# A change to a kernel

A Trainium2 kernel in Tile. Each change is traced through the code before it is run; then its result is given, and at the end why.

## The inputs

From the reference program:

~~~python
D_MODEL = 2048
BATCH = 1
SEQ = 256
DEPTH = 1
N_MIXERS = 3
N_MEM = 256
NORM_EPS = 1e-6
SSD_EXPAND = 2
SSD_INNER = SSD_EXPAND * D_MODEL
SSD_HEADDIM = 64
SSD_HEADS = SSD_INNER // SSD_HEADDIM
SSD_STATE = 128
SSD_GROUPS = 8
SSD_CONV = 4
SSD_CHUNK = 128
SSD_CONV_DIM = SSD_INNER + 2 * SSD_GROUPS * SSD_STATE
SSD_IN_DIM = SSD_INNER + SSD_CONV_DIM + 2 * SSD_HEADS
DT_MIN = 1e-3
DT_MAX = 1e-1
MLSTM_HEADS = 8
MLSTM_QK_DIM = D_MODEL // 2
MLSTM_V_DIM = D_MODEL
MLSTM_QK_HEAD = MLSTM_QK_DIM // MLSTM_HEADS
MLSTM_V_HEAD = MLSTM_V_DIM // MLSTM_HEADS
MLSTM_CHUNK = 128
MLSTM_IN_DIM = 2 * MLSTM_QK_DIM + 2 * MLSTM_V_DIM + 4 * MLSTM_HEADS
RG_WIDTH = D_MODEL
RG_BLOCKS = 8
RG_BLOCK_DIM = RG_WIDTH // RG_BLOCKS
RG_CONV = 4
RG_C = 8.0
RG_A_MIN = 0.9
RG_A_MAX = 0.999
XA_HEADS = 4
XA_HEAD_DIM = D_MODEL // XA_HEADS
FFN_DIM = 5632
FFN_CONV = 3
kernel_name = "bidir_hybrid_ssd_mlstm_rglru_trunk"
~~~

The reference program's inputs, by name, type and shape:

~~~text
x: float32 [1, 256, 2048]
mem: float32 [1, 256, 2048]
mem_norm: float32 [2048]
mix_norm: float32 [1, 2048]
xattn_norm: float32 [1, 2048]
xattn_wq: float32 [1, 2048, 2048]
xattn_wkv: float32 [1, 2048, 4096]
xattn_wo: float32 [1, 2048, 2048]
ffn_norm: float32 [1, 2048]
ffn_w_up: float32 [1, 2048, 11264]
ffn_conv_w: float32 [1, 3, 5632]
ffn_conv_b: float32 [1, 5632]
ffn_w_down: float32 [1, 5632, 2048]
ssd_w_in: float32 [1, 2048, 10368]
ssd_conv_w: float32 [1, 4, 6144]
ssd_conv_b: float32 [1, 6144]
ssd_dt_bias: float32 [1, 2, 64]
ssd_a_log: float32 [1, 2, 64]
ssd_d_skip: float32 [1, 64]
ssd_norm: float32 [1, 4096]
ssd_w_out: float32 [1, 4096, 2048]
mlstm_w_in: float32 [0, 2048, 6176]
mlstm_gate_bias: float32 [0, 4, 8]
mlstm_head_norm: float32 [0, 2048]
mlstm_w_out: float32 [0, 2048, 2048]
rglru_w_in: float32 [0, 2048, 4096]
rglru_conv_w: float32 [0, 4, 2048]
rglru_conv_b: float32 [0, 2048]
rglru_gate_w: float32 [0, 2, 8, 256, 512]
rglru_gate_b: float32 [0, 2, 8, 512]
rglru_lambda: float32 [0, 2, 2048]
rglru_w_out: float32 [0, 2048, 2048]
final_norm: float32 [2048]
~~~

## The kernel

This version passes the check below.

~~~python
from contextlib import ExitStack
import concourse.bass as bass
import concourse.tile as tile
from concourse import mybir
from concourse.masks import make_identity
from concourse._compat import with_exitstack
F32 = mybir.dt.float32
F32R = mybir.dt.float32r
AF = mybir.ActivationFunctionType
ALU = mybir.AluOpType
AX = mybir.AxisListType
P = 128
T = 256
D = 2048
INNER = 4096
GROUPS = 8
FFN = 5632
EPS = 1e-6
HEAD_SCALE = 512.0 ** -0.5
PARAM_WIDTHS = [
    ("g_mix", 16), ("g_xa", 16), ("g_ffn", 16), ("g_mem", 16), ("g_ssd", 32), ("dskip", 32),
    ("conv_w", 192), ("conv_b", 48), ("fconv_w", 132), ("fconv_b", 44), ("dt_bias", 1), ("a_log", 1),
]
PARAM_AT = {}
_at = 0
for _n, _w in PARAM_WIDTHS:
    PARAM_AT[_n] = _at
    _at += _w
NPARAM = _at
@with_exitstack
def kernel_body(
    ctx: ExitStack,
    tc: tile.TileContext,
    x: bass.AP,
    mem: bass.AP,
    params: bass.AP,
    final_norm: bass.AP,
    w_in: bass.AP,
    w_out: bass.AP,
    wq: bass.AP,
    wkv: bass.AP,
    wo: bass.AP,
    w_up: bass.AP,
    w_down: bass.AP,
    out: bass.AP,
):
    nc = tc.nc
    const = ctx.enter_context(tc.tile_pool(name="const", bufs=1))
    dram = ctx.enter_context(tc.tile_pool(name="dram", bufs=1, space=bass.MemoryType.DRAM))
    ring_raw = ctx.enter_context(tc.tile_pool(name="ring_raw", bufs=5))
    ring = ctx.enter_context(tc.tile_pool(name="ring", bufs=4))
    unit_pool = ctx.enter_context(tc.tile_pool(name="unit_pool", bufs=11))
    ps_g = ctx.enter_context(tc.tile_pool(name="ps_g", bufs=2, space=bass.MemoryType.PSUM))
    ps_m = ctx.enter_context(tc.tile_pool(name="ps_m", bufs=4, space=bass.MemoryType.PSUM))
    def sb(pool, shape, tag, dtype=F32, **kw):
        return pool.tile(shape, dtype, tag=tag, name=tag, **kw)
    def psum_g():
        return sb(ps_g, [P, 2, 512], "psg")
    def psum_m():
        return sb(ps_m, [P, 512], "psm")
    par = sb(const, [P, NPARAM], "par")
    nc.gpsimd.dma_start(out=par, in_=params)
    def pcol(name, i=0):
        c = PARAM_AT[name] + i
        return par[:, c:c + 1]
    ident = sb(const, [P, P], "ident")
    make_identity(nc, ident)
    ones = sb(const, [P, P], "ones")
    nc.gpsimd.memset(ones, 1.0)
    tri = sb(const, [P, 2, P], "tri")
    nc.gpsimd.memset(tri, 1.0)
    nc.gpsimd.affine_select(out=tri[:, 0, :], in_=tri[:, 0, :], compare_op=ALU.is_ge, fill=0.0,
                            base=0, pattern=[[1, P]], channel_multiplier=-1)
    nc.gpsimd.affine_select(out=tri[:, 1, :], in_=tri[:, 1, :], compare_op=ALU.is_ge, fill=0.0,
                            base=0, pattern=[[-1, P]], channel_multiplier=1)
    def new_unit():
        both = sb(unit_pool, [P, 4, 2, T], "unit", F32R)
        return both[:, :, 0, :], both[:, :, 1, :], both
    def split_scaled(unit, j, src, gcol):
        hi, lo, _ = unit
        nc.scalar.activation(out=hi[:, j, :], in_=src, func=AF.Identity, scale=gcol)
        nc.vector.scalar_tensor_tensor(out=lo[:, j, :], in0=src, scalar=gcol,
                                       in1=hi[:, j, :].bitcast(F32), op0=ALU.mult, op1=ALU.subtract)
    def split_plain(hi, lo, src):
        nc.scalar.copy(out=hi, in_=src)
        nc.vector.tensor_tensor(out=lo, in0=src, in1=hi.bitcast(F32), op=ALU.subtract)
    def load_raw(wv, k0, cols):
        width = sum(n for _, n in cols)
        kc = 1024 // width
        raw = sb(ring_raw, [P, kc, width], "raw")
        at = 0
        for c0, n in cols:
            nc.sync.dma_start(out=raw[:, :, at:at + n], in_=wv[:, k0:k0 + kc, c0:c0 + n])
            at += n
        return raw
    def load_weights(wv, k0, cols, raw=None):
        width = sum(n for _, n in cols)
        kc = 1024 // width
        if raw is None:
            raw = load_raw(wv, k0, cols)
        hi = sb(ring, [P, kc, width], "w_hi", F32R)
        lo = sb(ring, [P, kc, width], "w_lo", F32R)
        split_plain(hi, lo, raw)
        return hi, lo
    def kview(w):
        return w.rearrange("(kt p) n -> p kt n", p=P)
    def gemm_feat(units, wv, cols, k_first=0, first_raw=None):
        width = sum(n for _, n in cols)
        nft = width // P
        kc = 1024 // width
        nk = 4 * len(units)
        ps = psum_g()
        banks = [ps[:, b, :] for b in range((nft + 1) // 2)]
        for k0 in range(0, nk, kc):
            hi, lo = load_weights(wv, k_first + k0, cols, first_raw if k0 == 0 else None)
            for kk in range(kc):
                kt = k0 + kk
                uh = units[kt // 4][0][:, kt % 4, :]
                ul = units[kt // 4][1][:, kt % 4, :]
                for ft in range(nft):
                    dst = banks[ft // 2][:, (ft % 2) * T:(ft % 2 + 1) * T]
                    wh = hi[:, kk, ft * P:(ft + 1) * P]
                    wl = lo[:, kk, ft * P:(ft + 1) * P]
                    first = kt == 0 and ft % 2 == 0
                    last = kt == nk - 1 and (ft % 2 == 1 or ft == nft - 1)
                    nc.tensor.matmul(dst, wh, uh, start=first, stop=False, skip_group_check=True)
                    nc.tensor.matmul(dst, wh, ul, start=False, stop=False, skip_group_check=True)
                    nc.tensor.matmul(dst, wl, uh, start=False, stop=last, skip_group_check=True)
        return banks
    def gemm_feat_wide(units, wv, cols):
        nk = 4 * len(units)
        ps = psum_g()
        for k0 in range(0, nk, 4):
            hi, lo = load_weights(wv, k0, cols)
            for kk in range(4):
                kt = k0 + kk
                unit = units[kt // 4]
                for ft in range(2):
                    fs = slice(ft * P, (ft + 1) * P)
                    nc.tensor.matmul(ps[:, ft, :], hi[:, kk, fs], unit[2][:, kt % 4].rearrange("p s t -> p (s t)"),
                                     start=(kt == 0), stop=False, skip_group_check=True)
                    nc.tensor.matmul(ps[:, ft, :T], lo[:, kk, fs], unit[0][:, kt % 4, :], start=False,
                                     stop=(kt == nk - 1), skip_group_check=True)
        return ps
    def add_halves(dst, ps):
        nc.scalar.copy(out=dst, in_=ps[:, :, T:])
        nc.vector.tensor_tensor(out=dst, in0=ps[:, :, :T], in1=dst, op=ALU.add)
    def gemm_tok(units, wv, c0, k_first=0):
        nk = 4 * len(units)
        banks = [psum_m() for _ in range(2)]
        for k0 in range(0, nk, 2):
            hi, lo = load_weights(wv, k_first + k0, [(c0, 512)])
            order = [(0, 0), (0, 1), (1, 0), (1, 1)]
            if k0 == nk - 2:
                order = [(0, 0), (1, 0), (0, 1), (1, 1)]
            for kk, tt in order:
                kt = k0 + kk
                uh = units[kt // 4][0][:, kt % 4, tt * P:(tt + 1) * P]
                ul = units[kt // 4][1][:, kt % 4, tt * P:(tt + 1) * P]
                nc.tensor.matmul(banks[tt], uh, hi[:, kk, :], start=(kt == 0), stop=False)
                nc.tensor.matmul(banks[tt], uh, lo[:, kk, :], start=False, stop=False)
                nc.tensor.matmul(banks[tt], ul, hi[:, kk, :], start=False, stop=(kt == nk - 1))
        return banks
    def two(bank):
        return bank.rearrange("p (j t) -> p j t", t=T)
    def rows2(r):
        return r.unsqueeze(1).broadcast_to([P, 2, T])
    def add_square(pool, acc, src2, first):
        if first:
            nc.scalar.activation(out=acc, in_=src2, func=AF.Square)
        else:
            sq = sb(pool, [P, 2, T], "sq")
            nc.scalar.activation(out=sq, in_=src2, func=AF.Square)
            nc.vector.tensor_tensor(out=acc, in0=acc, in1=sq, op=ALU.add)
    def rsqrt_mean(pool, dst, total, n, tags=("rs_v", "rs_s")):
        shape = [dst.shape[0], dst.shape[1]]
        v = sb(pool, shape, tags[0])
        s = sb(pool, shape, tags[1])
        nc.vector.tensor_scalar(out=v, in0=total, scalar1=1.0 / n, scalar2=EPS, op0=ALU.mult, op1=ALU.add)
        nc.scalar.activation(out=s, in_=v, func=AF.Sqrt)
        nc.vector.reciprocal(out=dst, in_=s)
        nc.vector.tensor_tensor(out=v, in0=v, in1=dst, op=ALU.mult)
        nc.vector.tensor_tensor(out=v, in0=v, in1=s, op=ALU.add)
        nc.vector.tensor_scalar(out=v, in0=v, scalar1=0.5, scalar2=None, op0=ALU.mult)
        nc.vector.reciprocal(out=dst, in_=v)
    def inv_rms(pool, acc, dst, n, tags=("rs_v", "rs_s")):
        ps = psum_m()
        nc.tensor.matmul(ps[:, :T], ones, acc[:, 0, :], start=True, stop=False)
        nc.tensor.matmul(ps[:, :T], ones, acc[:, 1, :], start=False, stop=True)
        rsqrt_mean(pool, dst, ps[:, :T], n, tags)
    r_mix = sb(const, [P, T], "r_mix")
    r_ssd = sb(const, [P, T], "r_ssd")
    xT_d = sb(dram, [P, 16, T], "xT_d")
    cum_d = sb(dram, [2, P, P], "cum_d")
    ecum_d = sb(dram, [P, P], "ecum_d")
    w_in_v = kview(w_in)
    units_mix = [new_unit() for _ in range(4)]
    with tc.tile_pool(name="xin", bufs=1) as xin:
        xt = [sb(xin, [P, D], f"x{tt}") for tt in range(2)]
        dt_w = []
        for q4 in range(4):
            if q4 == 2:
                dt_w.append(load_raw(w_in_v, 0, [(10240, P)]))
            for tt in range(2):
                nc.sync.dma_start(out=xt[tt][:, q4 * 512:(q4 + 1) * 512],
                                    in_=x[tt * P:(tt + 1) * P, q4 * 512:(q4 + 1) * 512])
        ss = sb(xin, [P, 2, 4], "x_ss")
        for u in range(4):
            stage = sb(xin, [P, 4, T], "x_stage", bufs=2)
            for jj in range(2):
                ps = psum_m()
                for j in range(2):
                    kt = u * 4 + jj * 2 + j
                    for tt in range(2):
                        nc.tensor.transpose(out=ps[:, j * T + tt * P:j * T + (tt + 1) * P],
                                            in_=xt[tt][:, kt * P:(kt + 1) * P], identity=ident)
                for j in range(2):
                    split_scaled(units_mix[u], jj * 2 + j, two(ps)[:, j, :], pcol("g_mix", u * 4 + jj * 2 + j))
                nc.vector.tensor_copy(out=stage[:, jj * 2:jj * 2 + 2, :], in_=two(ps))
            nc.sync.dma_start(out=xT_d[:, u * 4:(u + 1) * 4, :], in_=stage)
        dt_bank = gemm_feat(units_mix, w_in_v, [(10240, P)], first_raw=dt_w[0])[0]
        for q4 in range(4):
            for tt in range(2):
                junk = sb(xin, [P, 512], "x_junk")
                nc.scalar.activation(out=junk, in_=xt[tt][:, q4 * 512:(q4 + 1) * 512], func=AF.Square,
                                     accum_out=ss[:, tt, q4:q4 + 1])
        tot = sb(xin, [P, 2], "x_tot")
        r_x = sb(xin, [P, 2], "r_x")
        nc.vector.tensor_reduce(out=tot, in_=ss, axis=AX.X, op=ALU.add)
        rsqrt_mean(xin, r_x, tot, D)
        ps = psum_m()
        for tt in range(2):
            rb = sb(xin, [P, P], "r_b", bufs=2)
            nc.vector.tensor_scalar(out=rb, in0=ones, scalar1=r_x[:, tt:tt + 1], scalar2=None, op0=ALU.mult)
            nc.tensor.matmul(ps[:, tt * P:(tt + 1) * P], rb, ident, start=(tt == 0), stop=(tt == 1), skip_group_check=True)
        nc.vector.tensor_copy(out=r_mix, in_=ps[:, :T])
    dt_tok = sb(const, [P, 2, P], "dt_tok")
    ldt_tok = sb(const, [P, 2, P], "ldt_tok")
    off_tok = sb(const, [P, 2, P], "off_tok")
    dx_tok = sb(const, [P, 2, 64], "dx_tok")
    units_y = []
    with tc.tile_pool(name="ssd", bufs=1) as ssd:
        acc_y = sb(ssd, [P, 2, T], "acc_y")
        room = [sb(ssd, [P, 8, T], "r"), sb(ssd, [P, 4, T], "t2", bufs=2)]
        pieces = [room[0][:, i, :] for i in range(8)] + [room[1][:, i, :] for i in range(4)]
        xr = pieces[0]
        nc.vector.tensor_tensor(out=xr, in0=dt_bank[:, :T], in1=r_mix, op=ALU.mult)
        nc.vector.tensor_scalar(out=xr, in0=xr, scalar1=pcol("dt_bias"), scalar2=None, op0=ALU.add)
        ex = pieces[1]
        nc.scalar.activation(out=ex, in_=xr, func=AF.Abs)
        nc.scalar.activation(out=ex, in_=ex, func=AF.Exp, scale=-1.0)
        w1 = pieces[2]
        nc.vector.tensor_scalar(out=w1, in0=ex, scalar1=1.0, scalar2=None, op0=ALU.add)
        lw = pieces[3]
        nc.scalar.activation(out=lw, in_=w1, func=AF.Ln)
        nc.vector.tensor_scalar(out=w1, in0=w1, scalar1=-1.0, scalar2=None, op0=ALU.add)
        eq = pieces[4]
        nc.vector.tensor_scalar(out=eq, in0=w1, scalar1=0.0, scalar2=None, op0=ALU.is_equal)
        nc.vector.tensor_tensor(out=w1, in0=w1, in1=eq, op=ALU.add)
        nc.vector.reciprocal(out=w1, in_=w1)
        nc.vector.tensor_tensor(out=lw, in0=lw, in1=w1, op=ALU.mult)
        nc.vector.tensor_tensor(out=lw, in0=lw, in1=eq, op=ALU.add)
        nc.vector.tensor_tensor(out=lw, in0=lw, in1=ex, op=ALU.mult)
        dtT = pieces[5]
        nc.vector.scalar_tensor_tensor(out=dtT, in0=xr, scalar=0.0, in1=lw, op0=ALU.max, op1=ALU.add)
        a_neg = sb(const, [P, 1], "a_neg")
        nc.scalar.activation(out=a_neg, in_=pcol("a_log"), func=AF.Exp)
        nc.vector.tensor_scalar(out=a_neg, in0=a_neg, scalar1=-1.0, scalar2=None, op0=ALU.mult)
        laT = pieces[6]
        nc.vector.tensor_scalar(out=laT, in0=dtT, scalar1=a_neg, scalar2=None, op0=ALU.mult)
        la_tok = pieces[7].rearrange("p (c l) -> p c l", l=P)
        for src, dst in ((dtT, dt_tok), (laT, la_tok)):
            ps = psum_m()
            for c in range(2):
                nc.tensor.transpose(out=ps[:, c * P:(c + 1) * P], in_=src[:, c * P:(c + 1) * P], identity=ident)
            nc.vector.tensor_copy(out=dst.rearrange("p c h -> p (c h)"), in_=ps[:, :T])
        cumT = pieces[8].rearrange("p (c l) -> p c l", l=P)
        for c in range(2):
            ps = psum_m()
            nc.tensor.matmul(ps[:, :T], la_tok[:, c, :], tri.rearrange("p d l -> p (d l)"), start=True, stop=True)
            nc.vector.tensor_copy(out=cumT[0:64, c, :], in_=ps[0:64, 0:P])
            nc.vector.tensor_copy(out=cumT[64:128, c, :], in_=ps[64:128, P:2 * P])
            nc.sync.dma_start(out=cum_d[c], in_=cumT[:, c, :])
        dec = pieces[9][:, :P]
        for c, end in ((0, P - 1), (1, 0)):
            rows = slice(c * 64, (c + 1) * 64)
            nc.vector.tensor_scalar(out=dec[rows], in0=cumT[rows, c, :], scalar1=cumT[rows, c, end:end + 1],
                                    scalar2=None, op0=ALU.subtract)
            nc.scalar.activation(out=dec[rows], in_=dec[rows], func=AF.Exp, scale=-1.0)
            nc.vector.tensor_tensor(out=dec[rows], in0=dec[rows], in1=dtT[rows, c * P:(c + 1) * P], op=ALU.mult)
        ps = psum_m()
        for c in range(2):
            nc.tensor.transpose(out=ps[:, c * P:(c + 1) * P], in_=cumT[:, c, :], identity=ident)
        nc.vector.tensor_scalar(out=ldt_tok, in0=dt_tok, scalar1=1e-37, scalar2=None, op0=ALU.max)
        nc.scalar.activation(out=ldt_tok, in_=ldt_tok, func=AF.Ln)
        nc.vector.tensor_tensor(out=off_tok.rearrange("p c h -> p (c h)"), in0=ldt_tok.rearrange("p c h -> p (c h)"),
                                in1=ps[:, :T], op=ALU.subtract)
        ecum = pieces[10][:, :P]
        for c in range(2):
            rows = slice((1 - c) * 64, (2 - c) * 64)
            nc.scalar.activation(out=ecum[rows], in_=cumT[rows, c, :], func=AF.Exp)
        nc.sync.dma_start(out=ecum_d, in_=ecum)
        ps = psum_m()
        nc.tensor.transpose(out=ps[:, :P], in_=dec, identity=ident)
        nc.vector.tensor_copy(out=dx_tok.rearrange("p c h -> p (c h)"), in_=ps[:, :P])
        def conv_silu(banks, f0s, dst):
            for b, bank in enumerate(banks):
                s = sb(ssd, [P, 2, T], "cv_s", bufs=2)
                nc.vector.tensor_tensor(out=s, in0=two(bank), in1=rows2(r_mix), op=ALU.mult)
                a = dst[:, 2 * b:2 * b + 2, :]
                for j in range(2):
                    f = f0s[2 * b + j]
                    w = lambda t: pcol("conv_w", f * 4 + t)
                    nc.scalar.activation(out=a[:, j, :], in_=s[:, j, :], func=AF.Identity, scale=w(2), bias=pcol("conv_b", f))
                    for tap, off in ((0, 2), (1, 1)):
                        nc.vector.scalar_tensor_tensor(out=a[:, j, off:], in0=s[:, j, :T - off], scalar=w(tap),
                                                       in1=a[:, j, off:], op0=ALU.mult, op1=ALU.add)
                    nc.vector.scalar_tensor_tensor(out=a[:, j, :T - 1], in0=s[:, j, 1:], scalar=w(3),
                                                   in1=a[:, j, :T - 1], op0=ALU.mult, op1=ALU.add)
                nc.scalar.activation(out=a, in_=a, func=AF.Silu)
        def project(g):
            xs = sb(ssd, [P, 4, T], "xs", bufs=2)
            conv_silu(gemm_feat(units_mix, w_in_v, [(INNER + g * 512, 512)]), [g * 4 + j for j in range(4)], xs)
            bc = sb(ssd, [P, 2, T], "bc", bufs=2)
            conv_silu(gemm_feat(units_mix, w_in_v, [(2 * INNER + g * P, P), (2 * INNER + 1024 + g * P, P)]),
                      [32 + g, 40 + g], bc)
            return xs, bc
        def project_z(g):
            sz = sb(ssd, [P, 4, T], "sz")
            for b, bank in enumerate(gemm_feat(units_mix, w_in_v, [(g * 512, 512)])):
                nc.vector.tensor_tensor(out=sz[:, 2 * b:2 * b + 2, :], in0=two(bank), in1=rows2(r_mix), op=ALU.mult)
                nc.scalar.activation(out=sz[:, 2 * b:2 * b + 2, :], in_=sz[:, 2 * b:2 * b + 2, :], func=AF.Silu)
            return sz
        ecum_v = ecum_d.rearrange("(d g j q) l -> g q d j l", d=2, g=GROUPS, q=2)
        cum_v = cum_d.rearrange("c (d g h) l -> c g d h l", d=2, g=GROUPS)
        def scan_group(g, xs, bc, sz):
            hs = slice(g * 8, (g + 1) * 8)
            er = sb(ssd, [P, 2, 4, P], "er")
            for q in range(2):
                for d in range(2):
                    nc.sync.dma_start(out=er[q * 64:(q + 1) * 64, d], in_=ecum_v[g, q, d].partition_broadcast(64))
            xs_tok = sb(ssd, [P, 2, 512], "xs_tok")
            xsd = sb(ssd, [P, 2, 512], "xsd")
            for c in range(2):
                ps = psum_m()
                for j in range(4):
                    nc.tensor.transpose(out=ps[:, j * P:(j + 1) * P], in_=xs[:, j, c * P:(c + 1) * P], identity=ident)
                nc.scalar.copy(out=xs_tok[:, c, :], in_=ps)
                nc.vector.tensor_tensor(out=xsd[:, c, :].rearrange("p (h f) -> p h f", f=64),
                                        in0=ps.rearrange("p (h f) -> p h f", f=64),
                                        in1=dx_tok[:, c, hs].unsqueeze(2).broadcast_to([P, 8, 64]), op=ALU.mult)
            b_tok = sb(ssd, [P, 2, P], "b_tok")
            ps = psum_m()
            for c in range(2):
                nc.tensor.transpose(out=ps[:, c * P:(c + 1) * P], in_=bc[:, 0, c * P:(c + 1) * P], identity=ident)
            nc.scalar.copy(out=b_tok.rearrange("p c n -> p (c n)"), in_=ps[:, :T])
            st = sb(ssd, [P, 2, 512], "st")
            for c in range(2):
                ps = psum_m()
                nc.tensor.matmul(ps, b_tok[:, c, :], xsd[:, c, :], start=True, stop=True)
                nc.scalar.copy(out=st[:, c, :], in_=ps)
            for c in range(2):
                cl = slice(c * P, (c + 1) * P)
                r = sb(ssd, [P, 2, 8, P], "r")
                nc.sync.dma_start(out=r, in_=cum_v[c, g].partition_broadcast(P))
                ps_cb = psum_m()
                nc.tensor.matmul(ps_cb[:, :P], bc[:, 0, cl], bc[:, 1, cl], start=True, stop=True)
                cb = sb(ssd, [P, 2, P], "cb")
                nc.vector.tensor_tensor(out=cb, in0=ps_cb[:, :P].unsqueeze(1).broadcast_to([P, 2, P]), in1=tri, op=ALU.mult)
                for h in range(8):
                    for d in range(2):
                        hd = d * 64 + g * 8 + h
                        nc.vector.tensor_scalar(out=r[:, d, h, :], in0=r[:, d, h, :], scalar1=off_tok[:, c, hd:hd + 1],
                                                scalar2=ldt_tok[:, c, hd:hd + 1], op0=ALU.add, op1=ALU.min)
                t2 = sb(ssd, [P, 8, P], "t2", bufs=2)
                for d in range(2):
                    nc.scalar.activation(out=r[:, d], in_=r[:, d], func=AF.Exp)
                for d in range(2):
                    nc.vector.tensor_tensor(out=r[:, d], in0=r[:, d],
                                            in1=cb[:, d:d + 1, :].broadcast_to([P, 8, P]), op=ALU.mult)
                nc.vector.tensor_tensor(out=t2, in0=r[:, 0], in1=r[:, 1], op=ALU.add)
                ps_o = psum_m()
                for j in range(4):
                    nc.tensor.matmul(ps_o[:, j * P:(j + 1) * P], st[:, 1 - c, j * P:(j + 1) * P], bc[:, 1, cl],
                                     start=(j == 0), stop=(j == 3), skip_group_check=True)
                ps_y = psum_m()
                for h in range(8):
                    dst = ps_y[(h % 2) * 64:(h % 2 + 1) * 64, (h // 2) * P:(h // 2 + 1) * P]
                    nc.tensor.matmul(dst, xs_tok[:, c, h * 64:(h + 1) * 64], t2[:, h, :],
                                     start=(h < 2), stop=(h >= 6), skip_group_check=True)
                for j in range(4):
                    nc.vector.scalar_tensor_tensor(out=xs[:, j, cl], in0=xs[:, j, cl], scalar=pcol("dskip", g * 4 + j),
                                                   in1=ps_y[:, j * P:(j + 1) * P], op0=ALU.mult, op1=ALU.add)
                yo = er[:, 1 - c]
                nc.vector.tensor_tensor(out=yo, in0=ps_o.rearrange("p (j l) -> p j l", l=P), in1=yo, op=ALU.mult)
                nc.vector.tensor_tensor(out=xs[:, :, cl], in0=xs[:, :, cl], in1=yo, op=ALU.add)
            unit = new_unit()
            for b in range(2):
                bs = slice(2 * b, 2 * b + 2)
                nc.vector.tensor_tensor(out=xs[:, bs, :], in0=xs[:, bs, :], in1=sz[:, bs, :], op=ALU.mult)
                add_square(ssd, acc_y, xs[:, bs, :], g == 0 and b == 0)
                for j in range(2 * b, 2 * b + 2):
                    split_scaled(unit, j, xs[:, j, :], pcol("g_ssd", g * 4 + j))
            units_y.append(unit)
        nxt = project(0)
        for g in range(GROUPS):
            cur = nxt
            if g + 1 < GROUPS:
                nxt = project(g + 1)
            sz = project_z(g)
            scan_group(g, *cur, sz)
        inv_rms(ssd, acc_y, r_ssd, INNER, ("cb", "b_tok"))
    def residual_units(pool, hT, units, wv, u, gname, acc_t, r=None, wide=True):
        unit = new_unit()
        banks = None if wide else gemm_feat(units, wv, [(u * 512, 512)])
        for b in range(2):
            hv = hT[:, u * 4 + 2 * b:u * 4 + 2 * b + 2, :]
            if wide:
                ps = gemm_feat_wide(units, wv, [(u * 512 + b * 256, 256)])
                if r is None:
                    nc.vector.tensor_tensor(out=hv, in0=ps[:, :, T:], in1=hv, op=ALU.add)
                    nc.vector.tensor_tensor(out=hv, in0=ps[:, :, :T], in1=hv, op=ALU.add)
                else:
                    t = sb(pool, [P, 2, T], "res_t", bufs=2)
                    add_halves(t, ps)
                    nc.vector.tensor_tensor(out=t, in0=t, in1=rows2(r), op=ALU.mult)
            else:
                t = sb(pool, [P, 2, T], "res_t", bufs=2)
                nc.vector.tensor_tensor(out=t, in0=two(banks[b]), in1=rows2(r), op=ALU.mult)
            if r is not None:
                nc.vector.tensor_tensor(out=hv, in0=t, in1=hv, op=ALU.add)
            add_square(pool, acc_t, hv, u == 0 and b == 0)
            for j in range(2 * b, 2 * b + 2):
                split_scaled(unit, j, hT[:, u * 4 + j, :], pcol(gname, u * 4 + j))
        return unit
    units_mem = [new_unit() for _ in range(4)]
    with tc.tile_pool(name="memp", bufs=1) as memp:
        mt = []
        for tt in range(2):
            m = sb(memp, [P, D], f"mem{tt}")
            nc.sync.dma_start(out=m, in_=mem[tt * P:(tt + 1) * P, :])
            ss = sb(memp, [P, 4], f"mss{tt}")
            for q4 in range(4):
                junk = sb(memp, [P, 512], "junk")
                nc.scalar.activation(out=junk, in_=m[:, q4 * 512:(q4 + 1) * 512], func=AF.Square,
                                     accum_out=ss[:, q4:q4 + 1])
            rs = sb(memp, [P, 1], f"mrs{tt}")
            tot = sb(memp, [P, 1], f"mtot{tt}")
            nc.vector.tensor_reduce(out=tot, in_=ss, axis=AX.X, op=ALU.add)
            rsqrt_mean(memp, rs, tot, D)
            nc.vector.tensor_scalar(out=m, in0=m, scalar1=rs, scalar2=None, op0=ALU.mult)
            mt.append(m)
        for u in range(4):
            for jj in range(2):
                ps = psum_m()
                for j in range(2):
                    kt = u * 4 + jj * 2 + j
                    for tt in range(2):
                        nc.tensor.transpose(out=ps[:, j * T + tt * P:j * T + (tt + 1) * P],
                                            in_=mt[tt][:, kt * P:(kt + 1) * P], identity=ident)
                for j in range(2):
                    split_scaled(units_mem[u], jj * 2 + j, two(ps)[:, j, :], pcol("g_mem", u * 4 + jj * 2 + j))
    with tc.tile_pool(name="res", bufs=1) as res:
        hT = sb(res, [P, 16, T], "hT")
        r_xa = sb(res, [P, T], "r_xa")
        r_ffn = sb(res, [P, T], "r_ffn")
        nc.sync.dma_start(out=hT, in_=xT_d)
        with tc.tile_pool(name="att", bufs=1) as att:
            w_out_v = kview(w_out)
            units_xa = []
            acc_h = sb(att, [P, 2, T], "acc_h")
            for u in range(4):
                units_xa.append(residual_units(att, hT, units_y, w_out_v, u, "g_xa", acc_h, r_ssd, wide=u >= 2))
            inv_rms(att, acc_h, r_xa, D)
            wkv_v = kview(wkv)
            wq_v = kview(wq)
            units_o = []
            r_col = sb(att, [P, 2], "r_col")
            ps = psum_m()
            for tt in range(2):
                nc.tensor.transpose(out=ps[:, tt * P:(tt + 1) * P], in_=r_xa[:, tt * P:(tt + 1) * P], identity=ident)
            nc.vector.tensor_scalar(out=r_col.unsqueeze(2), in0=ps[:, :T].rearrange("p (c l) -> p c l", l=P)[:, :, 0:1],
                                    scalar1=HEAD_SCALE, scalar2=None, op0=ALU.mult)
            def pair(tag, shape):
                return (sb(att, shape, tag + "_hi", F32R), sb(att, shape, tag + "_lo", F32R))
            def split_banks(dst, banks):
                for b, bank in enumerate(banks):
                    split_plain(dst[0][:, 2 * b:2 * b + 2, :], dst[1][:, 2 * b:2 * b + 2, :], two(bank))
                return dst
            def split_wide(dst, units, wv, c0):
                for b in range(2):
                    t = sb(att, [P, 2, T], "res_t", bufs=2)
                    add_halves(t, gemm_feat_wide(units, wv, [(c0 + b * 256, 256)]))
                    split_plain(dst[0][:, 2 * b:2 * b + 2, :], dst[1][:, 2 * b:2 * b + 2, :], t)
                return dst
            def query(hd):
                return split_wide(pair("q", [P, 4, T]), units_xa, wq_v, hd * 512)
            def key(hd):
                return split_wide(pair("k", [P, 4, T]), units_mem, wkv_v, hd * 512)
            def value(hd):
                v = pair("v", [P, 2, 512])
                for tt, bank in enumerate(gemm_tok(units_mem, wkv_v, D + hd * 512)):
                    split_plain(v[0][:, tt, :], v[1][:, tt, :], bank)
                return v
            def three(out_ap, lhsT, rhs, first, last):
                nc.tensor.matmul(out_ap, lhsT[0], rhs[0], start=first, stop=False, skip_group_check=True)
                nc.tensor.matmul(out_ap, lhsT[0], rhs[1], start=False, stop=False, skip_group_check=True)
                nc.tensor.matmul(out_ap, lhsT[1], rhs[0], start=False, stop=last, skip_group_check=True)
            def weights_of(hd, q, k):
                ps = psum_m()
                for tt in range(2):
                    for j in range(4):
                        three(two(ps)[:, tt, :], [a[:, j, tt * P:(tt + 1) * P] for a in q], [a[:, j, :] for a in k],
                              tt == 0 and j == 0, tt == 1 and j == 3)
                mx = sb(att, [P, 2], "mx")
                nc.vector.tensor_reduce(out=mx, in_=two(ps), axis=AX.X, op=ALU.max)
                nc.vector.scalar_tensor_tensor(out=mx, in0=mx, scalar=-1.0, in1=r_col, op0=ALU.mult, op1=ALU.mult)
                p_t = sb(att, [P, 2, T], "p_t")
                sm = sb(att, [P, 2], "sm")
                for tt in range(2):
                    nc.scalar.activation(out=p_t[:, tt, :], in_=two(ps)[:, tt, :], func=AF.Exp, scale=r_col[:, tt:tt + 1],
                                         bias=mx[:, tt:tt + 1], accum_out=sm[:, tt:tt + 1])
                nc.vector.reciprocal(out=sm, in_=sm)
                for tt in range(2):
                    nc.vector.tensor_scalar(out=p_t[:, tt, :], in0=p_t[:, tt, :], scalar1=sm[:, tt:tt + 1],
                                            scalar2=None, op0=ALU.mult)
                return p_t
            def attend(hd, p_t, v):
                ps = psum_m()
                for mm in range(2):
                    for tt in range(2):
                        nc.tensor.transpose(out=ps[:, mm * T + tt * P:mm * T + (tt + 1) * P],
                                            in_=p_t[:, tt, mm * P:(mm + 1) * P], identity=ident)
                pT = pair("pT", [P, 2, T])
                split_plain(pT[0], pT[1], two(ps))
                banks = []
                for b in range(2):
                    ps = psum_m()
                    for j in range(2):
                        c0 = (2 * b + j) * P
                        for mm in range(2):
                            three(two(ps)[:, j, :], [a[:, mm, c0:c0 + P] for a in v], [a[:, mm, :] for a in pT],
                                  j == 0 and mm == 0, j == 1 and mm == 1)
                    banks.append(ps)
                units_o.append(split_banks(new_unit(), banks))
            q, k, v = query(0), key(0), value(0)
            for hd in range(4):
                p_t = weights_of(hd, q, k)
                if hd < 3:
                    q = query(hd + 1)
                attend(hd, p_t, v)
                if hd < 3:
                    k, v = key(hd + 1), value(hd + 1)
            wo_v = kview(wo)
            units_ffn = []
            acc_f = sb(att, [P, 2, T], "acc_h")
            for u in range(4):
                units_ffn.append(residual_units(att, hT, units_o, wo_v, u, "g_ffn", acc_f))
            inv_rms(att, acc_f, r_ffn, D)
        with tc.tile_pool(name="ffn", bufs=1) as ffn:
            h_tok = sb(ffn, [P, 2, D], "h_tok")
            fn_bc = sb(ffn, [P, D], "fn_bc")
            nc.sync.dma_start(out=fn_bc, in_=final_norm.partition_broadcast(P))
            w_up_v = kview(w_up)
            w_down_v = kview(w_down)
            def ffn_unit(i):
                sg = sb(ffn, [P, 4, T], "sg")
                for b in range(2):
                    s = sb(ffn, [P, 2, T], "f_s", bufs=2)
                    add_halves(s, gemm_feat_wide(units_ffn, w_up_v, [(i * 512 + b * 256, 256)]))
                    nc.vector.tensor_tensor(out=s, in0=s, in1=rows2(r_ffn), op=ALU.mult)
                    a = sb(ffn, [P, 2, T], "f_a")
                    for j in range(2):
                        f = i * 4 + 2 * b + j
                        w = lambda t: pcol("fconv_w", f * 3 + t)
                        nc.scalar.activation(out=a[:, j, :], in_=s[:, j, :], func=AF.Identity, scale=w(1),
                                             bias=pcol("fconv_b", f))
                        nc.vector.scalar_tensor_tensor(out=a[:, j, 1:], in0=s[:, j, :T - 1], scalar=w(0),
                                                       in1=a[:, j, 1:], op0=ALU.mult, op1=ALU.add)
                        nc.vector.scalar_tensor_tensor(out=a[:, j, :T - 1], in0=s[:, j, 1:], scalar=w(2),
                                                       in1=a[:, j, :T - 1], op0=ALU.mult, op1=ALU.add)
                    nc.scalar.activation(out=sg[:, 2 * b:2 * b + 2, :], in_=a, func=AF.Silu)
                unit = new_unit()
                for b in range(2):
                    bs = slice(2 * b, 2 * b + 2)
                    s = sb(ffn, [P, 2, T], "f_s", bufs=2)
                    add_halves(s, gemm_feat_wide(units_ffn, w_up_v, [(FFN + i * 512 + b * 256, 256)]))
                    nc.vector.tensor_tensor(out=s, in0=s, in1=rows2(r_ffn), op=ALU.mult)
                    nc.vector.tensor_tensor(out=s, in0=s, in1=sg[:, bs, :], op=ALU.mult)
                    split_plain(unit[0][:, bs, :], unit[1][:, bs, :], s)
                return unit
            def to_tokens():
                for tt in range(2):
                    for q4 in range(4):
                        ps = psum_m()
                        for j in range(4):
                            nc.tensor.transpose(out=ps[:, j * P:(j + 1) * P],
                                                in_=hT[:, q4 * 4 + j, tt * P:(tt + 1) * P], identity=ident)
                        nc.scalar.copy(out=h_tok[:, tt, q4 * 512:(q4 + 1) * 512], in_=ps)
            units_h = []
            for i in range(6):
                units_h.append(ffn_unit(i))
                if i == 0:
                    to_tokens()
            for n in range(4):
                for tt, bank in enumerate(gemm_tok(units_h, w_down_v, n * 512)):
                    hv = h_tok[:, tt, n * 512:(n + 1) * 512]
                    nc.vector.tensor_tensor(out=hv, in0=bank, in1=hv, op=ALU.add)
            units_h = [ffn_unit(i) for i in range(6, 11)]
            fss = sb(ffn, [P, 2, 4], "fss")
            warm = sb(ffn, [P, 1], "warm")
            nc.vector.tensor_tensor(out=warm, in0=units_h[-1][1][:, 3, 0:1].bitcast(F32),
                                    in1=units_h[-1][1][:, 3, 0:1].bitcast(F32), op=ALU.mult)
            nc.scalar.activation(out=warm, in_=warm, func=AF.Sqrt)
            for n in range(4):
                ns = slice(n * 512, (n + 1) * 512)
                for tt, bank in enumerate(gemm_tok(units_h, w_down_v, n * 512, k_first=24)):
                    hv = h_tok[:, tt, ns]
                    nc.vector.tensor_tensor(out=hv, in0=bank, in1=hv, op=ALU.add)
                    junk = sb(ffn, [P, 512], "f_junk")
                    nc.scalar.activation(out=junk, in_=hv, func=AF.Square, accum_out=fss[:, tt, n:n + 1])
                    if n < 3:
                        nc.vector.tensor_tensor(out=hv, in0=hv, in1=fn_bc[:, ns], op=ALU.mult)
            for tt in range(2):
                frs = sb(ffn, [P, 1], f"frs{tt}")
                ftot = sb(ffn, [P, 1], f"ftot{tt}")
                nc.vector.tensor_reduce(out=ftot, in_=fss[:, tt, :], axis=AX.X, op=ALU.add)
                rsqrt_mean(ffn, frs, ftot, D, (f"rs_v{tt}", f"rs_s{tt}"))
                for n in range(4):
                    ns = slice(n * 512, (n + 1) * 512)
                    hv = h_tok[:, tt, ns]
                    if n == 3:
                        nc.vector.scalar_tensor_tensor(out=hv, in0=hv, scalar=frs, in1=fn_bc[:, ns],
                                                       op0=ALU.mult, op1=ALU.mult)
                    elif n == 1:
                        nc.scalar.activation(out=hv, in_=hv, func=AF.Copy, scale=frs)
                    else:
                        nc.vector.tensor_scalar(out=hv, in0=hv, scalar1=frs, scalar2=None, op0=ALU.mult)
                    nc.sync.dma_start(out=out[tt * P:(tt + 1) * P, ns], in_=hv)
def kernel(**inputs):
    import numpy as _np
    import concourse.bacc as _bacc
    import concourse.tile as _tile
    from concourse import mybir as _mybir
    from concourse.bass_utils import run_bass_kernel_spmd as _run
    def cols(a):
        return _np.asarray(a).reshape(-1, P).T
    def taps(a):
        a = _np.asarray(a)
        return a.reshape(a.shape[0], -1, P).transpose(2, 1, 0).reshape(P, -1)
    dskip = _np.broadcast_to(_np.asarray(inputs["ssd_d_skip"][0]).reshape(64, 1), (64, 64))
    params = _np.ascontiguousarray(_np.concatenate([
        cols(inputs["mix_norm"][0]), cols(inputs["xattn_norm"][0]), cols(inputs["ffn_norm"][0]),
        cols(inputs["mem_norm"]), cols(inputs["ssd_norm"][0]), cols(dskip),
        taps(inputs["ssd_conv_w"][0]), cols(inputs["ssd_conv_b"][0]),
        taps(inputs["ffn_conv_w"][0]), cols(inputs["ffn_conv_b"][0]),
        cols(inputs["ssd_dt_bias"][0]), cols(inputs["ssd_a_log"][0])], axis=1))
    feeds = [
        ("x", inputs["x"][0]), ("mem", inputs["mem"][0]), ("params", params),
        ("final_norm", inputs["final_norm"]), ("w_in", inputs["ssd_w_in"][0]), ("w_out", inputs["ssd_w_out"][0]),
        ("wq", inputs["xattn_wq"][0]), ("wkv", inputs["xattn_wkv"][0]), ("wo", inputs["xattn_wo"][0]),
        ("w_up", inputs["ffn_w_up"][0]), ("w_down", inputs["ffn_w_down"][0]),
    ]
    nc = _bacc.Bacc("TRN2", target_bir_lowering=False, num_devices=1)
    arrays, args = {}, []
    for name, a in feeds:
        a = _np.ascontiguousarray(a)
        arrays[f"in_{name}_dram"] = a
        args.append(nc.dram_tensor(f"in_{name}_dram", a.shape, _mybir.dt.from_np(a.dtype), kind="ExternalInput").ap())
    args.append(nc.dram_tensor("out_0_dram", (T, D), _mybir.dt.float32, kind="ExternalOutput").ap())
    with _tile.TileContext(nc, schedule_with_timeline_sim=True) as tc:
        kernel_body(tc, *args)
    r = _run(nc, [arrays], core_ids=[0])
    return r.results[0]["out_0_dram"].reshape(1, T, D)
~~~

## The check

Each version is built for the chip and then run in the instruction-level simulator with its race detector on. The run must end, and the outputs must be finite and agree with the reference within bounds. A version can fail by a data race, a semaphore race, a deadlock, NaN or inf, wrong values, a read of memory that it has not written, or a refusal by the build. The simulator fills memory that was never written with NaN and refuses most reads of bytes that still belong to an earlier tile. Tile gives a tile its slot at its first write; tiles of one tag take their slots in the order in which the code first writes them, while other ready work may be reordered; a deadlock over slots is found when the kernel is built.

## Change 1, to the kernel above

~~~diff
--- before.py
+++ after.py
@@ -1,4 +1,4 @@
-from contextlib import ExitStack
+from contextlib import ExitStack, nullcontext
 import concourse.bass as bass
 import concourse.tile as tile
 from concourse import mybir
@@ -93,14 +93,18 @@
             nc.sync.dma_start(out=raw[:, :, at:at + n], in_=wv[:, k0:k0 + kc, c0:c0 + n])
             at += n
         return raw
+    ahead = [0]
+    def urgent():
+        return tc.high_priority(offset=ahead[0]) if ahead[0] else nullcontext()
     def load_weights(wv, k0, cols, raw=None):
         width = sum(n for _, n in cols)
         kc = 1024 // width
-        if raw is None:
-            raw = load_raw(wv, k0, cols)
-        hi = sb(ring, [P, kc, width], "w_hi", F32R)
-        lo = sb(ring, [P, kc, width], "w_lo", F32R)
-        split_plain(hi, lo, raw)
+        with urgent():
+            if raw is None:
+                raw = load_raw(wv, k0, cols)
+            hi = sb(ring, [P, kc, width], "w_hi", F32R)
+            lo = sb(ring, [P, kc, width], "w_lo", F32R)
+            split_plain(hi, lo, raw)
         return hi, lo
     def kview(w):
         return w.rearrange("(kt p) n -> p kt n", p=P)
@@ -143,8 +147,9 @@
                                      stop=(kt == nk - 1), skip_group_check=True)
         return ps
     def add_halves(dst, ps):
-        nc.scalar.copy(out=dst, in_=ps[:, :, T:])
-        nc.vector.tensor_tensor(out=dst, in0=ps[:, :, :T], in1=dst, op=ALU.add)
+        with urgent():
+            nc.scalar.copy(out=dst, in_=ps[:, :, T:])
+            nc.vector.tensor_tensor(out=dst, in0=ps[:, :, :T], in1=dst, op=ALU.add)
     def gemm_tok(units, wv, c0, k_first=0):
         nk = 4 * len(units)
         banks = [psum_m() for _ in range(2)]
@@ -235,8 +240,7 @@
             nc.tensor.matmul(ps[:, tt * P:(tt + 1) * P], rb, ident, start=(tt == 0), stop=(tt == 1), skip_group_check=True)
         nc.vector.tensor_copy(out=r_mix, in_=ps[:, :T])
     dt_tok = sb(const, [P, 2, P], "dt_tok")
-    ldt_tok = sb(const, [P, 2, P], "ldt_tok")
-    off_tok = sb(const, [P, 2, P], "off_tok")
+    ncum_tok = sb(const, [P, 2, P], "ncum_tok")
     dx_tok = sb(const, [P, 2, 64], "dx_tok")
     units_y = []
     with tc.tile_pool(name="ssd", bufs=1) as ssd:
@@ -291,10 +295,8 @@
         ps = psum_m()
         for c in range(2):
             nc.tensor.transpose(out=ps[:, c * P:(c + 1) * P], in_=cumT[:, c, :], identity=ident)
-        nc.vector.tensor_scalar(out=ldt_tok, in0=dt_tok, scalar1=1e-37, scalar2=None, op0=ALU.max)
-        nc.scalar.activation(out=ldt_tok, in_=ldt_tok, func=AF.Ln)
-        nc.vector.tensor_tensor(out=off_tok.rearrange("p c h -> p (c h)"), in0=ldt_tok.rearrange("p c h -> p (c h)"),
-                                in1=ps[:, :T], op=ALU.subtract)
+        nc.vector.tensor_scalar(out=ncum_tok.rearrange("p c h -> p (c h)"), in0=ps[:, :T], scalar1=-1.0,
+                                scalar2=None, op0=ALU.mult)
         ecum = pieces[10][:, :P]
         for c in range(2):
             rows = slice((1 - c) * 64, (2 - c) * 64)
@@ -327,9 +329,11 @@
             return xs, bc
         def project_z(g):
             sz = sb(ssd, [P, 4, T], "sz")
-            for b, bank in enumerate(gemm_feat(units_mix, w_in_v, [(g * 512, 512)])):
-                nc.vector.tensor_tensor(out=sz[:, 2 * b:2 * b + 2, :], in0=two(bank), in1=rows2(r_mix), op=ALU.mult)
-                nc.scalar.activation(out=sz[:, 2 * b:2 * b + 2, :], in_=sz[:, 2 * b:2 * b + 2, :], func=AF.Silu)
+            for b in range(2):
+                sv = sz[:, 2 * b:2 * b + 2, :]
+                add_halves(sv, gemm_feat_wide(units_mix, w_in_v, [(g * 512 + b * 256, 256)]))
+                nc.vector.tensor_tensor(out=sv, in0=sv, in1=rows2(r_mix), op=ALU.mult)
+                nc.scalar.activation(out=sv, in_=sv, func=AF.Silu)
             return sz
         ecum_v = ecum_d.rearrange("(d g j q) l -> g q d j l", d=2, g=GROUPS, q=2)
         cum_v = cum_d.rearrange("c (d g h) l -> c g d h l", d=2, g=GROUPS)
@@ -367,18 +371,20 @@
                 nc.tensor.matmul(ps_cb[:, :P], bc[:, 0, cl], bc[:, 1, cl], start=True, stop=True)
                 cb = sb(ssd, [P, 2, P], "cb")
                 nc.vector.tensor_tensor(out=cb, in0=ps_cb[:, :P].unsqueeze(1).broadcast_to([P, 2, P]), in1=tri, op=ALU.mult)
+                t1 = r[:, 0]
+                t2 = sb(ssd, [P, 8, P], "t2", bufs=2)
                 for h in range(8):
-                    for d in range(2):
-                        hd = d * 64 + g * 8 + h
-                        nc.vector.tensor_scalar(out=r[:, d, h, :], in0=r[:, d, h, :], scalar1=off_tok[:, c, hd:hd + 1],
-                                                scalar2=ldt_tok[:, c, hd:hd + 1], op0=ALU.add, op1=ALU.min)
-                t2 = sb(ssd, [P, 8, P], "t2", bufs=2)
-                for d in range(2):
-                    nc.scalar.activation(out=r[:, d], in_=r[:, d], func=AF.Exp)
-                for d in range(2):
-                    nc.vector.tensor_tensor(out=r[:, d], in0=r[:, d],
-                                            in1=cb[:, d:d + 1, :].broadcast_to([P, 8, P]), op=ALU.mult)
-                nc.vector.tensor_tensor(out=t2, in0=r[:, 0], in1=r[:, 1], op=ALU.add)
+                    hf, hb = g * 8 + h, 64 + g * 8 + h
+                    nc.scalar.activation(out=t1[:, h, :], in_=t1[:, h, :], func=AF.Identity, bias=ncum_tok[:, c, hf:hf + 1])
+                    nc.vector.scalar_tensor_tensor(out=t1[:, h, :], in0=r[:, 1, h, :], scalar=ncum_tok[:, c, hb:hb + 1],
+                                                   in1=t1[:, h, :], op0=ALU.add, op1=ALU.min)
+                nc.scalar.activation(out=t1, in_=t1, func=AF.Exp)
+                for h in range(8):
+                    hf, hb = g * 8 + h, 64 + g * 8 + h
+                    nc.scalar.activation(out=t2[:, h, :], in_=cb[:, 1, :], func=AF.Copy, scale=dt_tok[:, c, hb:hb + 1])
+                    nc.vector.scalar_tensor_tensor(out=t2[:, h, :], in0=cb[:, 0, :], scalar=dt_tok[:, c, hf:hf + 1],
+                                                   in1=t2[:, h, :], op0=ALU.mult, op1=ALU.add)
+                nc.vector.tensor_tensor(out=t2, in0=t2, in1=t1, op=ALU.mult)
                 ps_o = psum_m()
                 for j in range(4):
                     nc.tensor.matmul(ps_o[:, j * P:(j + 1) * P], st[:, 1 - c, j * P:(j + 1) * P], bc[:, 1, cl],
@@ -403,12 +409,14 @@
                     split_scaled(unit, j, xs[:, j, :], pcol("g_ssd", g * 4 + j))
             units_y.append(unit)
         nxt = project(0)
+        ahead[0] = 500
         for g in range(GROUPS):
             cur = nxt
             if g + 1 < GROUPS:
                 nxt = project(g + 1)
             sz = project_z(g)
             scan_group(g, *cur, sz)
+        ahead[0] = 0
         inv_rms(ssd, acc_y, r_ssd, INNER, ("cb", "b_tok"))
     def residual_units(pool, hT, units, wv, u, gname, acc_t, r=None, wide=True):
         unit = new_unit()
~~~

### Trace

1. The diff, in order.
- The import gains `nullcontext`.
- `ahead`/`urgent()` are added. `load_weights` (tags `raw`, `w_hi`, `w_lo`) and `add_halves` run under `urgent()`.
- `ldt_tok` and `off_tok` ([P,2,P] each) leave `const`, and one `ncum_tok` of that shape arrives.
- The Ln block becomes a `tensor_scalar` by -1 from PSUM into `ncum_tok`.
- `project_z` turns from `gemm_feat` into two `gemm_feat_wide` calls plus `add_halves` into `sz`.
- The scan weights are rebuilt: `t1 = r[:, 0]`, an earlier `t2`, biases from `ncum_tok`, scales from `dt_tok`.
- `ahead[0] = 500` is set after `project(0)` and 0 after the group loop.

2. `urgent()` at the ends of its range. While `ahead[0]` is 0 it returns `nullcontext()`, so the dt GEMM, `project(0)` and everything from `inv_rms` on keep their order. For g = 0 to 7 it returns `tc.high_priority(offset=500)`. The printed lines do not define that method, so its signature cannot be tested here. It encloses only tracing of instructions, and dependencies come from tile accesses, so the change concerns order only.

3. Can the new order deadlock over slots? Take g = 2. Weight loads for `project(3)` and `project_z(2)` may run ahead of `scan_group(1)`. At worst `raw` (5) and `w_hi`/`w_lo` (4 each) fill with these. Their splits need ring slots, freed by matmuls; the matmuls need a `psg` slot (2), freed by `conv_silu` or `add_halves`. The `conv_silu` for g = 3 writes `xs` (2 slots), which needs `scan_group(1)` to finish. `add_halves` writes `sz` (1 slot), which also needs `scan_group(1)` to finish.

4. What does `scan_group(1)` need? It takes `psm` slots, `er`, `xs_tok`, `xsd`, `b_tok`, `st`, `r`, `cb`, `t2`, `sq` and a `unit`; none is a `raw`, ring or `psg` tile. Its `er` and `r` DMAs share the sync queue with weight loads, so a blocked load ahead of them deserves a question. Tile gives slots from a free pool while ordering, so a load takes its place with a release already ordered before it. A load that needs a later scan's release is therefore not placed ahead of that scan's DMA, and the chain has no cycle.

5. Units: 11 slots. `units_mix` holds 4, and units from g = 0 to 6 bring it to 11. The eighth unit needs a mix unit released, whose last readers are now the wide matmuls of `project_z(7)`. Those are traced before `scan_group(7)`; they need `psg`, and the `sz` write needs only `scan_group(6)`. No matmul there waits for the eighth unit. Closed.

6. `project_z` arithmetic. For b = 0 and 1 the columns are `g * 512 + b * 256`, width 256, so kc = 4 and k0 = 0, 4, 8, 12 cover nk = 16. At g = 7, b = 1 the columns are 3840 to 4095, inside INNER. `ps[:, ft, :]` is 512 fp32, exactly one bank. The first matmul with `start=(kt == 0)` covers all 512 columns and sets their bits. The `lo` matmul then accumulates into `:T`. The Trainium skill's PSUM page says a first matmul clears its bank's bits; ft = 0 and ft = 1 lie in different banks, so neither clears the other. The sum is wh·uh + wl·uh in the left half and wh·ul in the right: the three terms of `gemm_feat`.

7. `add_halves(sv, ps)`: ACT copies [P,2,256] into `sv`, then DVE adds `ps[:, :, :T]`, with one PSUM tensor input and one from SBUF. That is legal for VectorE. Both halves of `sz` are written before `xs * sz` reads them. ACT and DVE touch the same banks one after another, since the DVE add reads what ACT wrote. The scaling by `r_mix` follows in place.

8. `ncum_tok`: who writes it? `ps` holds transposed `cumT`: rows are positions, columns c·128 + channel. The `tensor_scalar` writes all 256 columns times -1. The read `ncum_tok[:, c, hf:hf + 1]` with hf = g·8+h (0 to 63) and hb = 64 to 127 stays inside 128. The old `ldt_tok`/`off_tok` readers were only in the scan block, and both are replaced. `dt_tok` is fully written by the earlier `tensor_copy`.

9. Are values preserved when `r` directions are merged by `min`? Forward: f = cumf_l - cumf_s, which is at most 0 where l ≥ s and at least 0 where l ≤ s, as `a_neg` is negative and dt is not. Backward: b = cumb_l - cumb_s with `tri[:, 1]` (s ≥ l), so b ≥ 0 where l ≥ s and ≤ 0 where l ≤ s. So `min(f, b)` is f for l > s, b for l < s, and about 0 on the diagonal. `cb[:, 0]` is nonzero only for l ≥ s and `cb[:, 1]` only for l ≤ s. The product (cb0·dt_f + cb1·dt_b)·exp(min) matches the old sum, diagonal included, where both exponents are zero. The exponent is at most zero up to rounding, so no overflow. The 1e-37 clamp served only Ln.

10. Instruction trips. For h = 0, ACT writes `t1[:, 0]` with Identity plus bias, and DVE adds `ncum` to `r[:, 1, 0]` and takes min with `t1`: op0 add, op1 min, in the right operand order. h = 3 and h = 7 use hf = g·8+3 and +7 in the same form. One Exp covers `t1` [P,8,128] after all eight. Then `t2[:, h]` is written by ACT Copy with a [P,1] scale and accumulated by DVE; all eight slices are filled before the full-width multiply. The single `r` DMA wrote both planes. Tile tracks these ACT–DVE dependencies, and every start partition is 0, so no quadrant mismatch arises.

11. Tags: `t2` is 1024 fp32 like `room[1]`, with 2 slots; its first write moved from after the Exps to ACT Copy. The previous `t2` is released by the `ps_y` matmuls, which do not depend on it. `const` shrinks by 1 KiB. No new pool grows.

12. Weighing. No data hazard, value change or capacity fault was found. The riskiest new access is the early high-priority write of one-slot `sz`, closed by its dependence on `scan_group(g-1)`, which needs none of the tiles the hoisted loads hold. What remains is the unprinted `high_priority` and slot ordering under it. The forecast is a pass.

Verdict before the run: it passes the check (chance of passing: 82 in 100).

### Result

The version passed the check. It also gave the right result on a Trainium2 chip.

## Why change 1 passed

A near version produced NaN or inf:

~~~text
NonfiniteError: dt.float32@r_2228_set+768:[[2048, 128], [1, 128]]_acted has 260 nonfinite elements, 1.5869140625%
~~~

From that version to this one (the hunks that bear on the fault; 7 others are left out):

~~~diff
--- before.py
+++ after.py
@@ -291,8 +296,6 @@
         for c in range(2):
             nc.tensor.transpose(out=ps[:, c * P:(c + 1) * P], in_=cumT[:, c, :], identity=ident)
-        nc.vector.tensor_scalar(out=off_tok, in0=dt_tok, scalar1=1e-37, scalar2=None, op0=ALU.max)
-        nc.scalar.activation(out=off_tok, in_=off_tok, func=AF.Ln)
-        nc.vector.tensor_tensor(out=off_tok.rearrange("p c h -> p (c h)"), in0=off_tok.rearrange("p c h -> p (c h)"),
-                                in1=ps[:, :T], op=ALU.subtract)
+        nc.vector.tensor_scalar(out=ncum_tok.rearrange("p c h -> p (c h)"), in0=ps[:, :T], scalar1=-1.0,
+                                scalar2=None, op0=ALU.mult)
         ecum = pieces[10][:, :P]
         for c in range(2):
@@ -367,13 +372,18 @@
                 cb = sb(ssd, [P, 2, P], "cb")
                 nc.vector.tensor_tensor(out=cb, in0=ps_cb[:, :P].unsqueeze(1).broadcast_to([P, 2, P]), in1=tri, op=ALU.mult)
-                for d in range(2):
-                    for h in range(8):
-                        hd = d * 64 + g * 8 + h
-                        nc.scalar.activation(out=r[:, d, h, :], in_=r[:, d, h, :], func=AF.Exp, bias=off_tok[:, c, hd:hd + 1])
+                t1 = r[:, 0]
                 t2 = sb(ssd, [P, 8, P], "t2", bufs=2)
-                for d in range(2):
-                    nc.vector.scalar_tensor_tensor(out=r[:, d], in0=r[:, d], scalar=3e38,
-                                                   in1=cb[:, d:d + 1, :].broadcast_to([P, 8, P]), op0=ALU.min, op1=ALU.mult)
-                nc.vector.tensor_tensor(out=t2, in0=r[:, 0], in1=r[:, 1], op=ALU.add)
+                for h in range(8):
+                    hf, hb = g * 8 + h, 64 + g * 8 + h
+                    nc.scalar.activation(out=t1[:, h, :], in_=t1[:, h, :], func=AF.Identity, bias=ncum_tok[:, c, hf:hf + 1])
+                    nc.vector.scalar_tensor_tensor(out=t1[:, h, :], in0=r[:, 1, h, :], scalar=ncum_tok[:, c, hb:hb + 1],
+                                                   in1=t1[:, h, :], op0=ALU.add, op1=ALU.min)
+                nc.scalar.activation(out=t1, in_=t1, func=AF.Exp)
+                for h in range(8):
+                    hf, hb = g * 8 + h, 64 + g * 8 + h
+                    nc.scalar.activation(out=t2[:, h, :], in_=cb[:, 1, :], func=AF.Copy, scale=dt_tok[:, c, hb:hb + 1])
+                    nc.vector.scalar_tensor_tensor(out=t2[:, h, :], in0=cb[:, 0, :], scalar=dt_tok[:, c, hf:hf + 1],
+                                                   in1=t2[:, h, :], op0=ALU.mult, op1=ALU.add)
+                nc.vector.tensor_tensor(out=t2, in0=t2, in1=t1, op=ALU.mult)
                 ps_o = psum_m()
                 for j in range(4):
~~~

The easiest place to break was Exp of the decay difference. With `a_neg` negative and dt not negative, the forward difference f = cumf_l - cumf_s turns positive for l < s, and the backward one for l > s. Far from the diagonal the Exp of either can leave fp32 range, although `cb` is zero there.

The near version applied Exp first, separately for each d and h: `func=AF.Exp, bias=off_tok[:, c, hd:hd + 1]`. Its `op0=ALU.min` with 3e38 stood in a later instruction, after the Exp loop, so inf was already written. The message names an activation on an `r` tile at +768, with rows 2048 apart and 128 columns. 768 = 6·128, so it is d = 0, h = 6, a forward plane. 260 of 16384 elements are 1.5869 %, as printed. That the overflow lies in the masked half is inferred; the message does not list the elements.

Here `op0=ALU.add, op1=ALU.min` forms min(f, b) before `nc.scalar.activation(out=t1, in_=t1, func=AF.Exp)`. On each side of the diagonal one of the two is not positive, so the exponent is at most zero up to rounding. dt enters as a factor from `dt_tok`, so Ln and its bias go. The deciding rule comes from the message (a nonfinite intermediate fails, even if clamped later) and from the code's signs.

The trace in hindsight. The forecast was right, and step 9 decided it: it worked out the signs of both differences and concluded that the exponent cannot exceed zero.

Step 11 is false in "The previous `t2` is released by the `ps_y` matmuls, which do not depend on it". Those matmuls read `t2[:, h, :]`, so they do depend on that tile. With `bufs=2`, a new `t2` also takes the slot of the tile two back; for the second `t2` of group 0 that is `room[1]`. The space and deadlock conclusions survive. Step 8 is also inexact in saying that the old readers were only in the scan block: the Ln and the subtract that wrote `off_tok` read `ldt_tok` too, but they go with the same change, so no reader is left.

Step 4 rests on a guess about how the builder places loads, and step 2 on the unprinted `high_priority`. The result settles both doubts for this kernel: the build accepted it and the run ended, also on the chip. The other counts, 3840 to 4095, 11 units and 1 KiB, hold.

To carry over. When a change to masked decay weights moves Exp or its clamp, check the sign of the exponent on the masked side and that the bound stands before Exp, because a later min or zero mask comes after the inf is written.
